# A change to a kernel

A Trainium2 kernel in raw Bass. Each change is traced through the code before it is run; then its result is given, and at the end why.

## The inputs

From the reference program:

~~~python
D_MODEL = 2048
BATCH = 1
SEQ = 256
DEPTH = 1
HEAD_DIM = 128
D_MIX = D_MODEL
GLA_HEADS = D_MIX // 2 // HEAD_DIM
GLA_DK = HEAD_DIM // 2
GLA_DV = HEAD_DIM
GLA_RANK = 16
GLA_TAU = 16.0
GLA_CHUNK = 64
FOX_HEADS = D_MIX // 4 // HEAD_DIM
FOX_BLOCK = 128
MEM_HEADS = 4
MEM_TOKENS = 256
N_OUT_HEADS = GLA_HEADS + FOX_HEADS + MEM_HEADS
D_FF = 4 * D_MODEL
EPS = 1e-6
N_MEM = 256
NSA_HEADS = 16
NSA_GROUPS = 4
NSA_HPG = NSA_HEADS // NSA_GROUPS
HEAD_DIM_2 = 64
NSA_WIDTH = NSA_HEADS * HEAD_DIM_2
KV_WIDTH = NSA_GROUPS * HEAD_DIM_2
CMP_LEN = 32
CMP_STRIDE = 16
CMP_HID = 2 * HEAD_DIM_2
SEL_BLK = 64
SEL_TOPN = 16
WIN = 512
Q_BLK = 128
FORCE_SCORE = 1e4
POOL_WINDOWS = (2, 4, 8, 16)
POOL_GROUPS = 4
POOL_WIDTH = D_MODEL // 2
POOL_GW = POOL_WIDTH // POOL_GROUPS
REL_BUCKETS = 32
REL_MAX_DIST = 2048
X_HEADS = 4
X_HEAD_DIM = 128
X_WIDTH = X_HEADS * X_HEAD_DIM
D_FF_2 = -(-8 * D_MODEL // (3 * 256)) * 256
_drawn_inputs = setup_inputs
def setup_inputs(seed=0):
    out = dict(first_inputs(seed))
    for name, value in second_inputs(seed + 1).items():
        if name != "x":
            out[name + "_2"] = value
    return out
def setup_inputs(seed=0):
    import zlib
    import numpy as np
    out = dict(_drawn_inputs(seed))
    spreads = {}
    factors = {'fox_q_norm_g': 8.0,
     'fox_k_norm_g': 8.0,
     'mem_norm_g': 6.809,
     'mem_q_norm_g': 8.0,
     'mem_k_norm_g': 8.0,
     'out_norm_g': 4.692,
     'mlp_norm_g': 2.924,
     'ln_ffn_post_2': 12.813,
     'cmp_pe_2': 16.68,
     'rel_bias_2': 7.553,
     'ln_mix_pre_2': 8.0,
     'ln_mix_post_2': 8.0,
     'ln_x_pre_2': 8.0,
     'ln_x_post_2': 8.0,
     'ln_mem_2': 8.0,
     'ln_ffn_pre_2': 3.119,
     'pool_scale_2': 8.0}
    for name, (base, spread) in spreads.items():
        noise = np.random.default_rng([zlib.crc32(name.encode()), seed]).standard_normal(out[name].shape)
        drawn = base * np.exp(spread * noise) if base else spread * noise
        out[name] = __import__('jax').numpy.asarray(drawn.astype(out[name].dtype))
    for name, factor in factors.items():
        out[name] = (out[name] * factor).astype(out[name].dtype)
    return out
~~~

## The kernel

This version passes the check below. Parts that the changes do not touch are left out, as marked.

~~~python
from contextlib import ExitStack
import numpy as np
import concourse.bass as bass
from concourse import mybir
F32 = mybir.dt.float32
F32R = mybir.dt.float32r
U32 = mybir.dt.uint32
BF16 = mybir.dt.bfloat16
ACT = mybir.ActivationFunctionType
ALU = mybir.AluOpType
AX = mybir.AxisListType.X
P = 128
S = 256
SB = S // P
D = 2048
KB = D // P
NT = 512
# ... lines 18 to 22 left out
HD = 128
# ... lines 24 to 31 left out
T1 = IN1 // NT
TAIL1 = IN1 - T1 * NT
# ... lines 34 to 37 left out
NQ, NKV, NGL = 0, 1024, 2560
# ... lines 39 to 42 left out
TAIL2 = IN2 - T2 * NT
# ... lines 44 to 50 left out
def shape_constants():
    j, i = np.arange(P)[:, None], np.arange(P)[None, :]
    ident = (j == i).astype(np.float32)
# ... lines 54 to 78 left out
C_ID, C_BLK = 0, P
# ... lines 80 to 83 left out
def hybrid_blocks_kernel(nc, a, c_base, c_bands, c_hot, out):
    es = ExitStack()
    with es:
# ... lines 87 to 96 left out
        def sem(name):
            return es.enter_context(nc.semaphore(name))
# ... lines 99 to 106 left out
        proj1 = sb("proj1", [P, SB, IN1], at=proj_at)
        proj2 = sb("proj2", [P, SB, IN2])
# ... lines 109 to 176 left out
        x2hi = sb("x2hi", [P, KB, S], F32R, at=proj_at + 24576)
        x2lo = sb("x2lo", [P, KB, S], F32R, at=proj_at + 40960)
# ... lines 179 to 183 left out
        ident = base[:, C_ID:C_ID + P]
        blkmask = base[:, C_BLK:C_BLK + 8]
        ps_a = es.enter_context(nc.psum_tensor("ps_a", [P, 4 * NT], F32))
        ps_b = es.enter_context(nc.psum_tensor("ps_b", [P, 4 * NT], F32))
        def bank(n):
            t = ps_a if n < 4 else ps_b
            return t[:, (n % 4) * NT:(n % 4 + 1) * NT]
# ... lines 191 to 195 left out
        hi_done, lo_done, pe_half, evicted = sem("hi_done"), sem("lo_done"), sem("pe_half"), sem("evicted")
        ld = {n: sem(f"ld_{n}") for n in ("ident", "gains", "gains2", "base", "gw2", "hot", "rel",
# ... lines 198 to 205 left out
        a_log, a_max, a_exp, a_pps, a_psb, a_o, a_out = (
# ... lines 207 to 213 left out
        ns = {n: sem("nsa_" + n) for n in ("rel", "tp", "tpsb", "flip", "bias", "dup", "t1", "t1s", "tk", "xpe", "t2", "t2_act", "t2_dve",
                                           "hid", "gelu", "hidr", "kv", "kvs", "log", "sub", "exp", "p", "pps", "psb",
                                           "oc", "cmp", "gate", "yps", "ysb", "pool", "pooled", "pool_hi", "vdup")}
        nb = {n: sem("branch_" + n) for n in ("logits", "max", "exp", "diag", "pt", "pt_act", "pt_dve", "pv", "y", "hi", "lo")}
# ... lines 218 to 220 left out
        seg = {}
# ... lines 222 to 245 left out
        def _(sp):
# ... lines 247 to 275 left out
            def tail(name, w, cols, n):
                c = seg[name][0]
                load(c, w[:, cols:cols + n].rearrange("(k p) n -> p k n", p=P),
                     raw[:, c % SLOTS].rearrange("p k n -> p (k n)")[:, 0:KB * n].rearrange("p (k n) -> p k n", n=n))
# ... lines 280 to 411 left out
        def _(act):
# ... lines 413 to 419 left out
            act.dma_start(base[:, 0:P], c_base[:, 0:P]).then_inc(ld["ident"], 16)
# ... lines 421 to 440 left out
            def evict(t, q_end, dst, n):
# ... lines 442 to 446 left out
                ins.then_inc(evicted, 1)
# ... lines 448 to 485 left out
            def tail(name, n):
                c0, q0, t0 = seg[name]
                for k in range(2):
                    hi(q0 + k, 0, chunk=c0, kn_=n)
            def square_sums(n):
# ... lines 491 to 493 left out
                elif n == 2:
                    act.wait_ge(evicted, seg["mlp"][2])
# ... lines 496 to 519 left out
            def enter(quads, name, free=None, halves=8, first=None, early=False, ahead_=3):
# ... lines 521 to 526 left out
                def ahead(k):
                    if k + 4 < halves:
                        hi(q0 + k + 4, 0, chunk=c0 + (k + 4) // 2)
# ... lines 530 to 578 left out
            def attn_rows(n, ps, q_scale, k_scale):
# ... lines 580 to 582 left out
                nc.scalar.activation(k[:].rearrange("p x s -> p (x s)"), ps[:, 1024:2048], ACT.Copy, scale=k_scale
                                     ).then_inc(a_tsb, 1)
            def exps(n, causal, ps=None):
                for half_ in range(2):
                    act.wait_ge(a_max, 2 * n + half_ + 1)
                    for y in range(4 * half_, 4 * half_ + 4):
                        keys = P if causal and y % 2 == 0 else S
                        src = pr[:, y, 0:keys] if causal else ps[:, y * S:(y + 1) * S]
# ... lines 591 to 593 left out
            def probs(n, ps):
                act.wait_ge(a_pps, n + 1)
                copy(pt[:, 0:4], ps[:, 0:1024].rearrange("p (x k n) -> p x k n", k=2, n=P)).then_inc(a_psb, 1)
            def head_squares(heads, src, col, blocks=range(SB)):
# ... lines 598 to 600 left out
                for b in blocks:
                    for hh in range(heads):
                        y = 16 * b + col + hh
                        ins = nc.scalar.activation(head_junk[:, b * heads + hh], src(hh, b), ACT.Square, accum_out=s_oss[:, y:y + 1])
                ins.then_inc(o_sq, 1)
            squared = []
            attn_rows(0, ps_b, gain2_t[:, G_FQ:G_FQ + 1], gain2_t[:, G_FK:G_FK + 1])
# ... lines 608 to 619 left out
            act.wait_ge(evicted, seg["wout"][2])
            nc.scalar.activation(proj1[:, :, GG:GG + 1024], proj1[:, :, GG:GG + 1024], ACT.Silu).then_inc(gate_done, 1)
            nc.scalar.activation(proj1[:, :, FG:FG + 512], proj1[:, :, FG:FG + 512], ACT.Sigmoid).then_inc(gate_done, 1)
            nc.scalar.activation(proj1[:, :, MG:MG + 512], proj1[:, :, MG:MG + 512], ACT.Sigmoid).then_inc(gate_done, 1)
            exps(0, True)
            decay(2)
            probs(0, ps_a)
            decay(3)
            act.wait_ge(a_o, 1)
            head_squares(4, lambda hh, b: ps_a[:, (2 * hh + b) * HD:(2 * hh + b + 1) * HD], 8)
            decay(4)
            attn_rows(1, ps_a, gain2_t[:, G_MQ:G_MQ + 1], gain2_t[:, G_MK:G_MK + 1])
# ... lines 632 to 635 left out
            exps(1, False, ps_a)
            probs(1, ps_a)
            act.wait_ge(gla["o"], 1)
            head_squares(8, lambda hh, b: ps_b[:, b * 1024 + hh * HD:b * 1024 + (hh + 1) * HD], 0, range(1))
            head_std(1)
            act.wait_ge(a_o, 2)
            head_squares(4, lambda hh, b: ps_a[:, (2 * hh + b) * HD:(2 * hh + b + 1) * HD], 12)
            head_std(2)
            enter("o", "wout")
# ... lines 645 to 649 left out
            linear("wout", 1, 2)
            for hh in range(NSA_H):
                act.wait_ge(ld["toep"], 16)
                act.dma_start(flip[:, hh], bass.AP(toep_dram.tensor, hh * 512, [[1, P], [1, S]])).then_inc(ld["flip"], 16)
            linear("wout", 2, 4)
            enter("n3", "mlp", q_end("wout"), early=True)
            square_sums(2)
            c0, q0, _ = seg["mlp"]
            def up_rows(g, i=None):
# ... lines 659 to 665 left out
                for b in range(SB):
                    nc.scalar.activation(g_row[:, b], bank(b), ACT.Relu, scale=s_rstd[:, b:b + 1]).then_inc(silu_done, 1)
# ... lines 668 to 671 left out
            def up_hi(g, i=None, base_=0):
                more = 0 if i is None else i
                act.wait_ge(u_tps, base_ + g + 1 + more)
                copy(uhi[:].rearrange("p k (b n) -> p b k n", b=SB),
                     ps_b[:, 1024:2048].rearrange("p (b k n) -> p b k n", b=SB, k=4)).then_inc(u_hi, 1)
# ... lines 677 to 701 left out
            act.wait_ge(evicted, seg["in2"][2] + 6)
# ... lines 703 to 706 left out
            tail("tail2", TAIL2)
            act.wait_ge(pe_half, q_end("tail2"))
# ... lines 709 to 714 left out
            act.wait_ge(evicted, seg["special"][2])
            nc.scalar.activation(gates, gates, ACT.Sigmoid).then_inc(ns["gate"], 1)
            act.wait_ge(ns["t1"], 1)
            for n in range(2):
                nc.scalar.activation(nqt[:, 4 * n:4 * n + 4].rearrange("p x s -> p (x s)"), ps_b[:, n * 1024:(n + 1) * 1024], ACT.Copy,
                                     scale=HD2 ** -0.5).then_inc(ns["t1s"], 1)
            act.wait_ge(ns["t2"], 1)
            copy(nkt[:, 0:2].rearrange("p g r s -> p (g r s)"), ps_b[:, 0:1024]).then_inc(ns["t2_act"], 1)
# ... lines 723 to 726 left out
            for n in range(2):
                c = slice(NM + n * D, NM + (n + 1) * D)
                nc.scalar.activation(proj2[:, :, c], proj2[:, :, c], ACT.Sigmoid).then_inc(merge_gate, 1)
            act.wait_ge(ns["hid"], 1)
            act.wait_ge(ns["hidr"], 1)
            for kv in range(2):
                nc.scalar.activation(hid[:, kv, :, 0:N_CMP], bank(4 + kv)[:, 0:NSA_G * N_CMP].rearrange("p (g n) -> p g n", n=N_CMP),
                                     ACT.Gelu_apprx_tanh).then_inc(ns["gelu"], 1)
            act.wait_ge(ns["yps"], 1)
            copy(yt[:, 0:4].rearrange("p x s -> p (x s)"), ps_a[:, 0:1024]).then_inc(ns["ysb"], 1)
# ... lines 737 to 767 left out
            m2 = {20 + 2 * j: (lambda j=j: hi_group("m2", j, x2hi)) for j in range(4)}
            m2[28] = lambda: square_sums(4)
            rest = linear("mixo", 0, 4, lambda t, tile, q: post_squares(tile, q), opened=8, behind=m2)
# ... lines 771 to 792 left out
            some("xv", 0, 2)
            evict(seg["xq"][2], q_end("xq"), lambda b: qx[:, b], 5)
            some("xv", 2, 4)
            attn_rows(2, ps_b, HD ** -0.5, 1.0)
            some("xv", 4, 8)
            exps(2, False, ps_b)
            ahead_of("xo")
            evict(seg["xv"][2], q_end("xv"), lambda b: xkv[:, b, 512:1024], 4)
            probs(2, ps_b)
            load_sqrt()
            enter("xo", "xo", q_end("xv"), halves=2)
# ... lines 804 to 811 left out
            def gate_rows(g, i=None):
# ... lines 813 to 819 left out
                for b in range(SB):
                    nc.scalar.activation(g_row[:, b], bank(b), ACT.Silu, scale=s_rstd[:, b:b + 1]).then_inc(silu_done, 1)
# ... lines 822 to 850 left out
        def _(pool):
            def load_rows(n, rows_, src):
                for j in range(4):
# ... lines 854 to 857 left out
                    pool.dma_start(rows_[:, :, c], a[src][0].rearrange("(b p) d -> p b d", p=P)[:, :, c]).then_inc(norm_loaded[n][j], 16)
# ... lines 859 to 864 left out
            normed = (proj1[:, :, FQ:FQ + 512], proj1[:, :, FK:FK + 512], mkv[:, :, 0:512], proj1[:, :, MQ:MQ + 512])
            pool.wait_ge(hn["rstd"], 1)
            for n, v in enumerate(normed):
                for b in range(SB):
                    rows_ = v[:, b].rearrange("p (h d) -> p h d", d=HD)
                    ins = G.tensor_tensor(rows_, rows_, s_hrstd[:, 8 * n + 4 * b:8 * n + 4 * b + 4].unsqueeze(2).to_broadcast([P, 4, HD]), ALU.mult)
                if n % 2:
                    ins.then_inc(hn["rows"], 1)
            pool.wait_ge(pe_half, seg["wout"][1])
# ... lines 874 to 901 left out
            for b in range(SB):
                pool.wait_ge(fx["over"], b + 1)
                ins = G.tensor_tensor(fox_mix[:, b], fox_mix[:, b], proj1[:, b, FG:FG + 512], ALU.mult)
# ... lines 905 to 908 left out
        def _(dve):
# ... lines 910 to 930 left out
            def linear(name, first, last, evict=None, kchunks=4, opened=0, behind={}):
# ... lines 932 to 934 left out
                for k in range(first * n, last * n):
                    if k >= opened:
                        lo(q0 + k, chunk=c0 + k // 2)
                    if k in behind:
                        behind[k]()
# ... lines 940 to 951 left out
            def looped(name, pairs, odd, proj):
                c0, q0, t0 = seg[name]
                def out_of(t, col):
                    for b in range(SB):
                        ins = V.tensor_scalar(proj[:, b, col], bank(2 * ((t0 + t) % 2) + b), s_rstd[:, b:b + 1], None, ALU.mult)
                    ins.then_inc(evicted, 1)
# ... lines 958 to 971 left out
                last = 2 * pairs - 1
                if odd:
                    for k in range(8):
                        lo(q0 + 16 * pairs + k, chunk=c0 + 8 * pairs + k // 2)
                        if k == 2:
                            dve.wait_ge(pe_half, q0 + 16 * pairs)
# ... lines 978 to 988 stand in the diff
                V.tensor_copy(stage_t[0:n, 0, 0:S], bank(2 * (t0 % 2))[0:n, 0:S]).then_inc(tail_sb, 1)
                dve.wait_ge(tail_ps, nth)
                for b in range(SB):
                    ins = V.tensor_scalar(proj[:, b, c1:c1 + n], bank(2 * (t0 % 2) + 1)[:, b * n:(b + 1) * n], s_rstd[:, b:b + 1], None, ALU.mult)
                ins.then_inc(evicted, 1)
# ... lines 994 to 1003 left out
            def turned_rows(quads, j, gain):
                t0 = QUADS[quads][0]
                for k in range(2 * j, 2 * j + 2):
# ... lines 1007 to 1010 left out
                    ps = bank(4 + (t0 + k + 2) % 4)
                    if gain is None:
                        ins = V.tensor_copy(stage_t[:, (t0 + k) % 2], ps)
                    else:
                        ins = V.tensor_tensor(stage_t[:, (t0 + k) % 2].rearrange("p (k n) -> p k n", n=P),
                                              ps.rearrange("p (k n) -> p k n", n=P),
# ... lines 1017 to 1026 left out
            def enter(quads, name, gain=None, halves=8, first=None, rows_of=None, late=False,
# ... lines 1028 to 1040 left out
                def ahead(k):
                    if k + 4 < halves:
                        lo(q0 + k + 4, chunk=c0 + (k + 4) // 2)
# ... lines 1044 to 1058 left out
                opening(n // 2, halves, begin, ahead)
            def post_gained(n):
                def evict(t, tile):
                    dve.wait_ge(ld["gain"], 16 * (n + 1))
                    for b in range(SB):
                        dve.wait_ge(post_sq, SB * (4 * n + t) + b + 1)
                        ins = V.tensor_tensor(ybuf[:, b, t * NT:(t + 1) * NT], bank(2 * (tile % 2) + b),
                                              post_gain[:, t * NT:(t + 1) * NT], ALU.mult)
                    ins.then_inc(evicted, 1)
# ... lines 1068 to 1082 left out
            link(V.tensor_copy(gain_t[:], bank(7)[:, 0:P]))
            link(V.tensor_copy(gain2_t[:], bank(7)[:, P:P + 16]))
# ... lines 1085 to 1092 left out
            def in1_out(pos, col):
                for b in range(SB):
                    ins = V.tensor_scalar(proj1[:, b, col], bank(2 * ((t0 + pos) % 2) + b), s_rstd[:, b:b + 1], None, ALU.mult)
                ins.then_inc(evicted, 1)
# ... lines 1097 to 1108 left out
            with dve.Fori(3, T1 // 2 - 1) as i:
# ... lines 1110 to 1116 left out
            def products(x, y, width, out_):
                for b in range(SB):
                    for hh in range(512 // width):
                        c = slice(hh * width, (hh + 1) * width)
                        ins = V.tensor_tensor_reduce(squares[:, b, c], x[:, b, c], y[:, b, c], 1.0, 0.0, ALU.mult, ALU.add,
                                                     accum_out=out_[:, b * (512 // width) + hh:b * (512 // width) + hh + 1])
                link(ins)
            fq, fk, mq, gq, gk = (proj1[:, :, c:c + 512] for c in (FQ, FK, MQ, GQ, GK))
# ... lines 1125 to 1127 left out
            for k in range(16):
                kk = 8 * (T1 - 2) + k
# ... lines 1130 to 1135 left out
                if k == 4:
                    dve.wait_ge(gla["tps"], 1)
                    V.tensor_scalar(gqt[:].rearrange("p x s -> p (x s)"), ps_b[:, 0:1024], GLA_DK ** -0.5, None, ALU.mult)
                if k == 5:
                    V.tensor_copy(gkt[:].rearrange("p x s -> p (x s)"), ps_b[:, 1024:2048]).then_inc(gla["tsb"], 1)
                if k == 7:
                    V.tensor_scalar(s_hss, s_hss, 1.0 / HD, EPS, ALU.mult, ALU.add).then_inc(hn["var"], 1)
                    dve.wait_ge(gla["gaps"], 1)
                    V.tensor_copy(gat[:], bank(4)[0:GLA_RANK, 0:S]).then_inc(gla["gat"], 1)
                    V.tensor_scalar(fct[:, 0], bank(5)[0:4, 0:S], fbias[:, 0:1], None, ALU.add).then_inc(fx["z"], 1)
# ... lines 1146 to 1148 left out
                if k == 11:
                    dve.wait_ge(gla["zps"], 1)
                    link(V.tensor_tensor(gl[:], ps_b[:, 1024:2048].rearrange("p (x s) -> p x s", s=S),
# ... lines 1152 to 1155 left out
            def log_decays():
                dve.wait_ge(gla["ln"], 1)
                link(V.scalar_tensor_tensor(gl[:], gl[:], 0.0, gz[:], ALU.min, ALU.subtract))
                for x in range(4):
                    ins = V.tensor_tensor_scan(gbt[:, x], g_ones[:], gl[:, x], 0.0, ALU.mult, ALU.add)
                ins.then_inc(gla["b"], 1)
                dve.wait_ge(fx["ln"], 1)
                link(V.scalar_tensor_tensor(fct[:, 0], fct[:, 0], 0.0, fct[:, 1], ALU.min, ALU.subtract))
                link(V.tensor_tensor_scan(fct[:, 2], g_ones[0:4, :], fct[:, 0], 0.0, ALU.mult, ALU.add))
                link(V.tensor_copy(fc_parts[:, 0], fct[:, 2]))
                link(V.tensor_tensor(fct[:, 3], fct[:, 2], fc_parts[:, 0], ALU.subtract))
                link(V.tensor_copy(fc_parts[:, 1], fct[:, 3]))
# ... lines 1168 to 1176 stand in the diff
            for b in range(SB):
                ins = V.tensor_tensor(att[:].rearrange("p (x b t) n -> p x b t n", b=SB, t=2)[:, :, b],
                                      ident.unsqueeze(1).unsqueeze(1).to_broadcast([P, 4, 2, P]),
                                      s_diag[:, 8 * b:8 * b + 8].rearrange("p (x t) -> p x t", t=2).unsqueeze(3).to_broadcast([P, 4, 2, P]),
                                      ALU.mult)
            V.memset(gqe[:], 0.0).then_inc(gla["att0"], 1)
# ... lines 1183 to 1193 left out
            def scores(l):
                dve.wait_ge(gla["s"], l + 1)
                ps = ps_b[:, (l % 2) * 1024:(l % 2 + 1) * 1024]
                if l == 7:
                    V.tensor_copy(att10[:], ps.rearrange("p (y n) -> p y n", n=P)).then_inc(gla["att"], 1)
# ... lines 1199 to 1203 left out
                V.copy_predicated(att[:].rearrange("p y (m t) -> p y m t", t=2 * w)[:, :, :, w:],
                                  m.rearrange("p (m t) -> p m t", t=2 * w)[:, :, w:].unsqueeze(1).to_broadcast([P, 16, P // (2 * w), w]),
                                  ps.rearrange("p (y m t) -> p y m t", y=16, t=w)).then_inc(gla["att"], 1)
            def maxima(n, ps, causal):
                dve.wait_ge(a_log, n + 1)
                for half_ in range(2):
                    c = slice(4 * half_, 4 * half_ + 4)
                    if causal:
                        for y in range(4 * half_, 4 * half_ + 4):
                            b = y % 2
                            keys = S if b else P
                            ins = V.tensor_tensor_reduce(pr[:, y, 0:keys], ps[:, y * S:y * S + keys],
                                                         base[:, C_CAUSAL + b * S:C_CAUSAL + b * S + keys], 1.0, 3 * NEG, ALU.add, ALU.max,
                                                         accum_out=s_max[:, y:y + 1])
                    else:
                        ins = V.reduce_max(s_max[:, c], ps[:, half_ * 1024:(half_ + 1) * 1024].rearrange("p (y k) -> p y k", k=S), axis=AX)
                    link(ins)
                    V.tensor_scalar(s_neg[:, c], s_max[:, c], -1.0, None, ALU.mult).then_inc(a_max, 1)
            def probs(n, ps):
                dve.wait_ge(a_pps, n + 1)
                V.tensor_copy(pt[:, 4:8], ps[:, 1024:2048].rearrange("p (x k n) -> p x k n", k=2, n=P)).then_inc(a_psb, 1)
# ... lines 1225 to 1241 left out
            def turned_probs(n, ps):
                dve.wait_ge(a_pps, n + 1)
                V.tensor_copy(pt[:, 4:8], ps[:, 1024:2048].rearrange("p (x k n) -> p x k n", k=2, n=P)).then_inc(a_psb, 1)
            maxima(0, ps_a, True)
            for l in range(8):
# ... lines 1247 to 1249 left out
                if l == 2:
                    link(head_weights(0))
                    turned_probs(0, ps_a)
                if l == 3:
                    dve.wait_ge(a_o, 1)
                    dve.wait_ge(o_sq, 1)
                    V.tensor_copy(fox_o[:].rearrange("p b (h d) -> p h b d", d=HD),
                                  ps_a[:, 0:1024].rearrange("p (h b d) -> p h b d", b=SB, d=HD)).then_inc(a_out, 1)
                    head_var(0)
                if l == 5:
                    maxima(1, ps_a, False)
            scores(7)
            turned_probs(1, ps_a)
# ... lines 1263 to 1266 left out
            link(V.tensor_copy(second.rearrange("p h d -> p (h d)"), ps_b[:, 1024:2048]))
            for hh in range(GLA_H):
                o = second[:, hh]
                ins = V.tensor_tensor_reduce(o, o, ps_b[:, 1024 + hh * HD:1024 + (hh + 1) * HD], 1.0, 0.0, ALU.mult, ALU.add, accum_out=s_oss[:, 16 + hh:17 + hh])
# ... lines 1271 to 1273 left out
            def head_out(n):
                for b in range(SB):
                    if n < 8:
                        src, g = ps_b[:, b * 1024 + n * HD:b * 1024 + (n + 1) * HD], GG + n * HD
                    else:
                        src, g = ps_a[:, (2 * (n - 12) + b) * HD:(2 * (n - 12) + b + 1) * HD], MG + (n - 12) * HD
                    y = 16 * b + n
                    ins = V.scalar_tensor_tensor(mix[:, b, n * HD:(n + 1) * HD], src, s_orstd[:, y:y + 1], proj1[:, b, g:g + HD],
# ... lines 1282 to 1295 left out
            enter("o", "wout", gain_t[:, G_OUT:G_OUT + 16], late=True)
            def add_to(dst, sem_):
                def evict(t, tile):
                    for b in range(SB):
                        ins = V.tensor_tensor(dst[:, b, t * NT:(t + 1) * NT], dst[:, b, t * NT:(t + 1) * NT],
                                              bank(2 * (tile % 2) + b), ALU.add)
# ... lines 1302 to 1307 left out
            V.tensor_copy(toep[:], bank(4)[0:16, :]).then_inc(ns["tpsb"], 1)
            linear("wout", 0, 3, add_to(h, evicted), opened=8)()
            for n in range(8):
                dve.wait_ge(ns["flip"], n + 1)
                V.tensor_copy(bias[:, 2 * n:2 * n + 2].rearrange("p h k -> p (h k)"), bank(4 + n % 4)).then_inc(ns["bias"], 1)
            rest_wout = linear("wout", 3, 4, add_to(h, evicted))
            enter("n3", "mlp", gain_t[:, G_MLP:G_MLP + 16], first=rest_wout, early=True)
            row_scale(2)
            def up_lo(g, i=None, base_=0):
                more = 0 if i is None else i
                dve.wait_ge(u_hi, base_ + g + 1 + more)
                V.tensor_tensor(ulo[:].rearrange("p k (b n) -> p b k n", b=SB),
                                ps_b[:, 1024:2048].rearrange("p (b k n) -> p b k n", b=SB, k=4),
                                uhi[:].rearrange("p k (b n) -> p b k n", b=SB).bitcast(F32), ALU.subtract).then_inc(u_lo, 1)
            def down_add(dst, t, q, i=None, per=16, first=False, n0=0, banks=2):
# ... lines 1323 to 1325 left out
                for b in range(SB):
                    ps = bank(banks + 2 * (t % 2) + b)
                    d = dst[:, b, t * NT:(t + 1) * NT]
                    ins = V.tensor_copy(d, ps) if first else V.tensor_tensor(d, d, ps, ALU.add)
# ... lines 1330 to 1368 left out
            before = looped("in2", T2 // 2, True, proj2)
# ... lines 1370 to 1373 left out
            tail(2, "tail2", TAIL2, before, proj2, T2 * NT)
            dve.wait_ge(pe_half, q_end("tail2"))
# ... lines 1376 to 1382 left out
            for kv in range(2):
                rawt = ps_a[:, kv * 1024:(kv + 1) * 1024].rearrange("p (g s) -> p g s", s=S)
# ... lines 1385 to 1393 left out
            V.tensor_copy(nkt[:, 2:4].rearrange("p g r s -> p (g r s)"), ps_b[:, 1024:2048]).then_inc(ns["t2_dve"], 1)
# ... lines 1395 to 1400 left out
            V.tensor_copy(yt[:, 4:8].rearrange("p x s -> p (x s)"), ps_a[:, 1024:2048]).then_inc(ns["ysb"], 1)
            dve.wait_ge(ns["kv"], 1)
            for t in range(2):
                V.tensor_copy(kcbd[t * HD2:(t + 1) * HD2, :, t], bank(6)[t * HD2:(t + 1) * HD2, 0:64].rearrange("p (g n) -> p g n", n=16))
            for g2 in range(2):
                ins = V.tensor_tensor(vbd[:, g2], bank(7)[:, g2 * HD2:(g2 + 1) * HD2].unsqueeze(1).to_broadcast([P, 8, HD2]),
# ... lines 1407 to 1409 left out
            lg = bank(4).rearrange("p (b h n) -> p b h n", b=SB, n=16)
# ... lines 1411 to 1428 left out
            V.tensor_copy(pct[:].rearrange("p b x n -> p (b x n)"), bank(5)).then_inc(ns["psb"], 1)
            dve.wait_ge(ns["pool"], 1)
            V.tensor_tensor(yt[:], ps_a[:, :].rearrange("p (x s) -> p x s", s=S),
                            gain2_t[:, G_POOL:G_POOL + 8].unsqueeze(2).to_broadcast([P, 8, S]), ALU.mult).then_inc(ns["pooled"], 1)
            def branch_maxima(x):
                if x >= 2:
                    dve.wait_ge(nb["pt"], 2 * (x - 1))
                for t in range(2):
                    dve.wait_ge(nb["logits"], 2 * x + t + 1)
# ... lines 1438 to 1446 left out
            def weights(x):
# ... lines 1448 to 1455 left out
                V.tensor_tensor(diag[:, x % 2], ident.unsqueeze(1).to_broadcast([P, 8, P]),
# ... lines 1457 to 1475 left out
            V.tensor_copy(cmp_o[:].rearrange("p x s -> p (x s)"), ps_a[:, :]).then_inc(ns["cmp"], 1)
# ... lines 1477 to 1495 left out
            def merge(t, tile):
                br, n = t % 2, t // 2
                for b in range(SB):
                    dst = mix[:, b, n * NT:(n + 1) * NT]
                    gv = proj2[:, b, NM + br * D + n * NT:NM + br * D + (n + 1) * NT]
                    if br == 0:
                        ins = V.tensor_tensor(dst, bank(2 * (tile % 2) + b), gv, ALU.mult)
                    else:
                        ins = V.tensor_tensor(gv, bank(2 * (tile % 2) + b), gv, ALU.mult)
                ins.then_inc(evicted, 1)
                if br == 1:
                    dve.wait_ge(evicted, tile + 1)
                    for b in range(SB):
                        dst = mix[:, b, n * NT:(n + 1) * NT]
                        ins = V.tensor_tensor(dst, dst, proj2[:, b, NM + D + n * NT:NM + D + (n + 1) * NT], ALU.add)
# ... lines 1511 to 1514 left out
            m2.update({20 + 2 * j: (lambda j=j: lo_group("m2", j, x2hi, x2lo)) for j in range(4)})
            m2[28] = lambda: row_scale(4)
            rest = linear("mixo", 0, 4, post_gained(0), opened=8, behind=m2)
# ... lines 1518 to 1546 left out
            some("xv", 0, 8)
            maxima(2, ps_b, False)
            ahead_of("xo")
            probs(2, ps_b)
            dve.wait_ge(a_o, 3)
            for b in range(SB):
                ins = V.tensor_tensor(mix[:, b, 0:512].rearrange("p (h d) -> p h d", d=HD),
                                      ps_b[:, 0:1024].rearrange("p (h b d) -> p h b d", b=SB, d=HD)[:, :, b],
# ... lines 1555 to 1563 left out
            def up_rows(g, i=None):
# ... lines 1565 to 1569 left out
                for b in range(SB):
                    ins = V.scalar_tensor_tensor(u_row[:, b], bank(2 + b), s_rstd[:, b:b + 1], g_row[:, b], ALU.mult, ALU.mult)
# ... lines 1572 to 1626 left out
        def _(pe):
            mm = nc.tensor.matmul
            def half(q, banks, kbs, first, last, cols=NT, i=None, halves=0, xh=None, xl=None):
# ... lines 1630 to 1636 left out
                for j, kb in enumerate(kbs):
                    for b in range(SB):
                        o = bank(banks[b])[:, 0:cols]
# ... lines 1640 to 1644 left out
            def free(t, i=None, tiles=0):
                if t >= 2:
                    pe.wait_ge(evicted, t - 1 + (0 if i is None else i * tiles))
            def tile(name, t, kchunks=4, kb0=0, i=None, tiles=0, halves=0, ahead=None, behind={}, x=(None, None)):
                c0, q0, t0 = seg[name]
                g = t0 + t
                free(g, i, tiles)
                n = 2 * kchunks
                for k in range(n):
                    if k == n - 2 and ahead is not None:
                        ahead()
                    half(q0 + t * n + k, (2 * (g % 2), 2 * (g % 2) + 1), (kb0 + 2 * k, kb0 + 2 * k + 1), k == 0, k == n - 1,
                         i=i, halves=halves, xh=x[0], xl=x[1])
                    if k in behind:
                        behind[k]()
            def looped(name, pairs):
                tile(name, 1)
# ... lines 1662 to 1671 stand in the diff
                    w0, w1_ = (w[:, q % 4].rearrange("p k n -> p (k n)")[:, 0:8 * n].rearrange("p (k n) -> p k n", n=n) for w in (whi, wlo))
                    for j in range(8):
                        x0, x1 = xhi[:, 8 * k + j], xlo[:, 8 * k + j]
                        mm(o, w0[:, j], x0, start=k == 0 and j == 0, stop=False)
# ... lines 1676 to 1682 stand in the diff
            def turn_group(quads, src, ready, j):
                t0 = QUADS[quads][0]
                ready(j)
                for k in range(2 * j, 2 * j + 2):
                    b, kb = quad_dst(quads, k)
                    if t0 + k >= 4:
                        pe.wait_ge(t_y, t0 + k - 3)
                    o = bank(4 + (t0 + k + 2) % 4)
                    for m in range(4):
                        ins = nc.tensor.transpose(o[:, m * P:(m + 1) * P], src[:, b, (kb + m) * P:(kb + m + 1) * P], ident)
                    ins.then_inc(t_ps, 1)
            def enter(quads, name, src, ready, halves=8, early=False):
# ... lines 1695 to 1699 left out
                def first_half(k):
# ... lines 1701 to 1703 left out
                    elif k == 0:
                        pe.wait_ge(evicted, tile0)
# ... lines 1706 to 1710 left out
            pe.wait_ge(ld["ident"], 16)
            pe.wait_ge(ld["gains"], 16 * 8)
            nc.tensor.transpose(bank(7)[:, 0:P], gains[:], ident).then_inc(gain_ps, 1)
            pe.wait_ge(ld["gains2"], 16 * 6)
            nc.tensor.transpose(bank(7)[:, P:P + 16], gains2[:], base[0:16, C_ID:C_ID + 16]).then_inc(gain_ps, 1)
# ... lines 1716 to 1719 left out
            tile("memkv", 1, ahead=lambda: turn_group("n2", h, loaded(1), 0))
# ... lines 1721 to 1724 left out
            with pe.Fori(2, T1 // 2 - 1) as i:
# ... lines 1726 to 1728 left out
            def gla_rows():
                for n, col in enumerate((GQ, GK)):
                    for x in range(4):
                        for b in range(SB):
                            ins = nc.tensor.transpose(ps_b[:, n * 1024 + x * S + b * P:n * 1024 + x * S + (b + 1) * P],
                                                      proj1[:, b, col + x * P:col + (x + 1) * P], ident)
                ins.then_inc(gla["tps"], 1)
            def decay_rows():
                pe.wait_ge(gla["tsb"], 1)
                for n, (col, rank) in enumerate(((GA, GLA_RANK), (FF, 4))):
                    for b in range(SB):
                        ins = nc.tensor.transpose(bank(4 + n)[0:rank, b * P:(b + 1) * P], proj1[:, b, col:col + rank], ident)
                ins.then_inc(gla["gaps"], 1)
            def decays():
                pe.wait_ge(gla["gat"], 1)
                pe.wait_ge(ld["gw2"], 32)
                for x in range(4):
                    ins = mm(ps_b[:, 1024 + x * S:1024 + (x + 1) * S], gw2[:, x * P:(x + 1) * P], gat[:], start=True, stop=True)
                ins.then_inc(gla["zps"], 1)
            def transposes_of(ps, qs, ks):
                for n, src in enumerate((qs, ks)):
                    for x in range(4):
                        for b in range(SB):
                            ins = nc.tensor.transpose(ps[:, n * 1024 + x * S + b * P:n * 1024 + x * S + (b + 1) * P],
                                                      src[:, b, x * P:(x + 1) * P], ident)
                ins.then_inc(a_tps, 1)
            def fox_rows():
                pe.wait_ge(hn["rows"], 1)
                pe.wait_ge(gla["z"], 1)
                transposes_of(ps_b, proj1[:, :, FQ:FQ + 512], proj1[:, :, FK:FK + 512])
            between = {3: gla_rows, 6: decay_rows, 9: decays, 14: fox_rows}
            for t in range(T1 - 2, T1):
                free(t0 + t)
                for k in range(8):
# ... lines 1763 to 1770 stand in the diff
                if l >= 2:
                    pe.wait_ge(gla["att"], l - 1)
                q, k = gqe[:, l % 2], gke[:, l % 2]
                for x in range(4):
                    c = (l % 2) * 1024 + x * S
                    if l == 7:
                        ins = mm(ps_b[:, c:c + S], k[:, x, 0:P], q[:, x].rearrange("p t n -> p (t n)"), start=True, stop=True)
                        continue
                    for b in range(SB):
                        ins = mm(ps_b[:, c + b * P:c + (b + 1) * P], k[:, x, b * P:(b + 1) * P], q[:, x, :, b * 64:(b + 1) * 64],
                                 start=True, stop=True)
                ins.then_inc(gla["s"], 1)
            def gla_out():
                for b in range(SB):
                    pe.wait_ge(gla["att"], 7 + b)
                    for hh in range(GLA_H):
                        x, t = hh // 2, hh % 2
                        o = ps_b[:, b * 1024 + hh * P:b * 1024 + (hh + 1) * P]
                        ins = mm(o, att[:, (x * SB + b) * 2 + t], proj1[:, b, GV + hh * P:GV + (hh + 1) * P], start=True, stop=b == 0)
# ... lines 1790 to 1798 stand in the diff
                        o = ps[:, y * S:y * S + keys]
                        q, k = (qt1, kt1) if n < 2 else (qt, kt)
                        ins = mm(o, q[:, hh, b * P:(b + 1) * P], k[:, hh, 0:keys], start=True, stop=not forget)
                        if forget:
                            one = base[0:4, C_SEL:C_ALL].bitcast(BF16)[:, hh * (S + P):(hh + 1) * (S + P)]
                            for part in range(3):
# ... lines 1805 to 1811 stand in the diff
                    for k in range(1 if causal and y % 2 == 0 else 2):
                        ins = nc.tensor.transpose(ps[:, y * S + k * P:y * S + (k + 1) * P], pr[:, y, k * P:(k + 1) * P], ident)
                ins.then_inc(a_pps, 1)
            def weigh(ps, n, v, causal):
                pe.wait_ge(a_psb, 2 * (n + 1))
                for y in range(8):
                    last = 0 if causal and y % 2 == 0 else 1
                    for k in range(last + 1):
                        ins = mm(ps[:, y * HD:(y + 1) * HD], pt[:, y, k], v(y // 2, k), start=k == 0, stop=k == last)
# ... lines 1821 to 1827 stand in the diff
            level(2)
            weigh(ps_a, 0, lambda hh, k: proj1[:, k, FV + hh * HD:FV + (hh + 1) * HD], True)
            level(3)
            pe.wait_ge(a_out, 1)
# ... lines 1832 to 1838 stand in the diff
            turn(ps_a, 1, False)
            gla_out()
            weigh(ps_a, 1, lambda hh, k: mkv[:, k, 512 + hh * HD:512 + (hh + 1) * HD], False)
            enter("o", "wout", mix, lambda j: pe.wait_ge(o_rows, 4))
            pe.wait_ge(ld["hot"], 16)
            pe.wait_ge(ns["rel"], 1)
            pe.wait_ge(t_y, sum(QUADS["o"]))
            mm(bank(4)[0:16, :], relt[0:33, :], hot[0:33, 0:512], start=True, stop=True).then_inc(ns["tp"], 1)
            tile("wout", 1)
            tile("wout", 2)
            pe.wait_ge(ns["tpsb"], 1)
            pe.wait_ge(ld["flip"], 16 * NSA_H)
            for n in range(8):
                if n >= 4:
                    pe.wait_ge(ns["bias"], n - 3)
                mm(bank(4 + n % 4), hot[:, 512:512 + P], flip[:, 2 * n:2 * n + 2].rearrange("p h k -> p (h k)"),
                   start=True, stop=True).then_inc(ns["flip"], 1)
            def added(j):
                pe.wait_ge(ns["bias"], 8)
                pe.wait_ge(evicted, seg["wout"][2] + j + 1)
            tile("wout", 3, ahead=lambda: turn_group("n3", h, added, 0))
# ... lines 1860 to 1866 left out
            def u_transposes(g, i=None, base_=0):
# ... lines 1868 to 1871 left out
                for b in range(SB):
                    for j in range(4):
                        ins = nc.tensor.transpose(ps_b[:, 1024 + (b * 4 + j) * P:1024 + (b * 4 + j + 1) * P],
                                                  u_row[:, b, j * P:(j + 1) * P], ident)
# ... lines 1876 to 1882 left out
            def mlp_downs(q, g, i=None, ahead=None):
                more = 0 if i is None else i
                pe.wait_ge(u_lo, g + 1 + more)
                for t in range(4):
                    if t == 3 and ahead is not None:
                        ahead()
# ... lines 1889 to 1903 left out
            mlp_downs(q0 + k0, ng - 2)
            pe.wait_ge(d_add, 4 * (ng - 1))
            u_transposes(ng - 1)
            def downs_added(j):
                pe.wait_ge(d_add, 4 * ng if j else 4 * (ng - 1) + 1)
            mlp_downs(q0 + k0 + 8, ng - 1, ahead=lambda: turn_group("n4", h, downs_added, 0))
# ... lines 1910 to 1916 stand in the diff
                    for g in range(NSA_G):
                        for b in range(SB):
                            c = ((2 * g + n) if swap else (4 * n + g)) * S + b * P
                            ins = nc.tensor.transpose(ps[:, c:c + P], kdup[:, b, kind, g].rearrange("p x d -> p (x d)"), ident)
# ... lines 1921 to 1931 stand in the diff
            pe.wait_ge(ns["t2_act"], 1)
            for kv in range(2):
                pe.wait_ge(sp_loaded[kv], 16)
                for l in range(CMP_LEN // 2):
                    w = raw[:, (special0 + kv) % SLOTS].rearrange("p k n -> p (k n)")[:, l * P:(l + 1) * P]
                    ins = mm(bank(4 + kv)[:, 0:NSA_G * N_CMP], w, xpe[:, kv, l].rearrange("p g n -> p (g n)"),
# ... lines 1938 to 1941 left out
            for x in range(8):
                for b in range(SB):
                    ins = mm(ps_a[:, x * S:(x + 1) * S], proj2[:, b, NU + x * P:NU + (x + 1) * P], band[:, b, x // 2],
# ... lines 1945 to 1948 left out
            mm(bank(6)[:, 0:64], cw2[:, 0:2].rearrange("p x d -> p (x d)"), hid[:, 0].rearrange("p g n -> p (g n)"), start=True, stop=True)
            for g2 in range(2):
                ins = mm(bank(7)[:, g2 * HD2:(g2 + 1) * HD2], hidr[:, g2].rearrange("p x n -> p (x n)"), cw2[:, 2],
# ... lines 1952 to 1954 left out
            for b in range(SB):
                for x in range(8):
                    ins = mm(bank(4)[:, (b * 8 + x) * 32:(b * 8 + x + 1) * 32], nqt[:, x, b * P:(b + 1) * P],
# ... lines 1958 to 1962 left out
            for x in range(8):
                g = x // 2
                for k in range(2):
                    ins = mm(ps_a[:, x * S:(x + 1) * S], wp[:, g, k, (x % 2) * P:(x % 2 + 1) * P], yt[:, 2 * g + k],
# ... lines 1967 to 1969 left out
            for b in range(SB):
                for g2 in range(2):
                    ins = nc.tensor.transpose(bank(5)[:, (b * 2 + g2) * P:(b * 2 + g2 + 1) * P],
                                              pc[:, b, 8 * g2:8 * g2 + 8].rearrange("p h n -> p (h n)"), ident)
            ins.then_inc(ns["pps"], 1)
            def branch_qk(x):
# ... lines 1976 to 1979 left out
                for t in range(2):
# ... lines 1981 to 1983 left out
                    mm(pair_bank(x)[:, c + 2 * S:c + 3 * S], nqt[r, x, 0:P], nkt[r, x // 2, :, 0:P], start=True, stop=True
                       ).then_inc(nb["logits"], 1)
# ... lines 1986 to 1988 left out
            for x in range(8):
                ins = mm(ps_a[:, x * S:(x + 1) * S], vbd[:, x // 4, 2 * (x % 4):2 * (x % 4) + 2].rearrange("p h d -> p (h d)"),
                         pct[:, :, x // 4], start=True, stop=True)
            ins.then_inc(ns["oc"], 1)
            for x in range(8):
                if x < 7:
                    branch_qk(x + 1)
                ps = pair_bank(x)
                pe.wait_ge(nb["diag"], x + 1)
                for r in range(2):
                    for t in range(2):
                        for b in range(SB):
                            for k in range(b + 1):
                                c = r * 512 + t * S + b * P if k == 0 else 1024 + r * 512 + t * P
                                ins = mm(ps[:, c:c + P], branch_prob(x, t, r, b)[:, k * P:(k + 1) * P],
# ... lines 2004 to 2007 left out
                o = ps[:, 0:512]
# ... lines 2009 to 2024 left out
            tile("br", 7, 2, 8, ahead=lambda: turn_group("y1", mix, merged, 0))
            enter("y1", "mixo", mix, merged, early=True)
            tile("mixo", 1)
            tile("mixo", 2, behind={2 * j + 1: (lambda j=j: turn_group("m2", mix, loaded(2), j)) for j in range(4)})
# ... lines 2029 to 2032 left out
            tile("xk", 0, x=(x2hi, x2lo), behind={4 + j: (lambda j=j: turn_group("n5", h, residual_rows, j)) for j in range(4)})
            c0, q0, t0 = seg["xq"]
            free(t0)
            for k in range(8):
                if k % 2 == 0:
                    pe.wait_ge(t_lo, QUADS["n5"][0] + k + 2)
                half(q0 + k, (2 * (t0 % 2), 2 * (t0 % 2) + 1), (2 * k, 2 * k + 1), k == 0, k == 7)
# ... lines 2040 to 2046 stand in the diff
            enter("xo", "xo", mix, lambda j: pe.wait_ge(a_out, 2), halves=2)
            for t in range(1, 4):
                tile("xo", t, 1)
            enter("n6", "ffn", h, lambda j: pe.wait_ge(post_done, 8 + 2 * (j + 1)))
            c0, q0, _ = seg["ffn"]
            gbase, sbase, dbase = D_FF // NT, 2 * (D_FF // NT), 4 * (D_FF // NT)
# ... lines 2053 to 2102 left out
~~~

## The check

Each version is built for the chip and then run in the instruction-level simulator with its race detector on. The run must end, and the outputs must be finite and agree with the reference within bounds. A version can fail by a data race, a semaphore race, a deadlock, NaN or inf, wrong values, a read of memory that it has not written, or a refusal by the build. The simulator fills memory that was never written with NaN and refuses most reads of bytes that still belong to an earlier tile.

## Change 1, to the kernel above

~~~diff
--- before.py
+++ after.py
@@ -978,11 +978,13 @@
                             out_of(last, slice(last * NT, (last + 1) * NT))
                     last += 1
                 return q0 + 8 * (last + 1), lambda: out_of(last, slice(last * NT, (last + 1) * NT))
-            def tail(nth, name, n, before, proj, c1):
+            def tail(nth, name, n, before, proj, c1, ahead=None):
                 c0, q0, t0 = seg[name]
                 for k in range(2):
                     lo(q0 + k, chunk=c0, kn_=n)
                 q, out_of = before
+                if ahead is not None:
+                    ahead()
                 dve.wait_ge(pe_half, q)
                 out_of()
                 dve.wait_ge(pe_half, q0 + 2)
@@ -1168,9 +1170,8 @@
                 link(V.tensor_tensor(fct[:, 2], fct[:, 3], fc_parts[:, 1], ALU.subtract))
                 V.tensor_copy(fc_parts[:, 2], fct[:, 2]).then_inc(fx["c"], 1)
             def last_out():
-                log_decays()
                 in1_out(T1 - 1, cols(IN1_LAST[1]))
-            tail(1, "tail1", TAIL1, (q0 + 8 * T1, last_out), proj1, T1 * NT)
+            tail(1, "tail1", TAIL1, (q0 + 8 * T1, last_out), proj1, T1 * NT, ahead=log_decays)
             dve.wait_ge(pe_half, q_end("tail1"))
             dve.wait_ge(ld["base"], 16)
             link(V.tensor_scalar(s_diag, s_diag, GLA_DK ** -0.5, None, ALU.mult))
@@ -1662,10 +1663,10 @@
                 with pe.Fori(1, pairs) as i:
                     tile(name, 0, i=i, tiles=2, halves=16)
                     tile(name, 1, i=i, tiles=2, halves=16)
-            def tail(nth, name, n):
+            def tail(name, n):
                 c0, q0, t0 = seg[name]
                 free(t0)
-                o, rows_ = bank(2 * (t0 % 2))[0:n, 0:S], bank(2 * (t0 % 2) + 1)
+                o = bank(2 * (t0 % 2))[0:n, 0:S]
                 for k in range(2):
                     q = q0 + k
                     pe.wait_ge(lo_done, q + 1)
@@ -1676,7 +1677,9 @@
                         mm(o, w1_[:, j], x0, start=False, stop=False)
                         ins = mm(o, w0[:, j], x1, start=False, stop=k == 1 and j == 7)
                     ins.then_inc(pe_half, 1)
+            def turn_tail(nth, name, n):
                 pe.wait_ge(tail_sb, nth)
+                rows_ = bank(2 * (seg[name][2] % 2) + 1)
                 for b in range(SB):
                     ins = nc.tensor.transpose(rows_[:, b * n:(b + 1) * n], stage_t[0:n, 0, b * P:(b + 1) * P], base[0:n, C_ID:C_ID + n])
                 ins.then_inc(tail_ps, 1)
@@ -1763,8 +1766,7 @@
                     half(q0 + 8 * t + k, (2 * ((t0 + t) % 2), 2 * ((t0 + t) % 2) + 1), (2 * k, 2 * k + 1), k == 0, k == 7)
                     if 8 * (t - T1 + 2) + k in between:
                         between[8 * (t - T1 + 2) + k]()
-            tail(1, "tail1", TAIL1)
-            pe.wait_ge(evicted, seg["wout"][2])
+            tail("tail1", TAIL1)
             def level(l):
                 pe.wait_ge(gla["q"], l + 1)
                 pe.wait_ge(gla["k"], l + 1)
@@ -1790,9 +1792,9 @@
                         if b:
                             ins = mm(o, att10[:, hh], proj1[:, 0, GV + hh * P:GV + (hh + 1) * P], start=False, stop=True)
                     ins.then_inc(gla["o"], 1)
-            def logits(ps, n, forget):
+            def logits(ps, n, forget, heads=range(4)):
                 pe.wait_ge(a_tsb, n + 1)
-                for hh in range(4):
+                for hh in heads:
                     for b in range(SB):
                         y = 2 * hh + b
                         keys = P if forget and b == 0 else S
@@ -1805,7 +1807,7 @@
                                 c = fc_parts[:, part]
                                 mm(o, c[:, b * P:(b + 1) * P], one[:, 0:keys], start=False, stop=False)
                                 ins = mm(o, one[:, S:S + P], c[:, 0:keys], start=False, stop=part == 2)
-                ins.then_inc(a_log, 1)
+                return ins
             def turn(ps, n, causal):
                 pe.wait_ge(a_exp, n + 1)
                 for y in range(8):
@@ -1821,7 +1823,12 @@
                 ins.then_inc(a_o, 1)
             pe.wait_ge(fx["c"], 1)
             pe.wait_ge(ld["base"], 16)
-            logits(ps_a, 0, True)
+            assert seg["tail1"][2] % 2 == 0
+            pe.wait_ge(evicted, seg["tail1"][2])
+            logits(ps_a, 0, True, (2, 3))
+            turn_tail(1, "tail1", TAIL1)
+            pe.wait_ge(evicted, seg["wout"][2])
+            logits(ps_a, 0, True, (0, 1)).then_inc(a_log, 1)
             level(0)
             level(1)
             turn(ps_a, 0, True)
@@ -1832,7 +1839,7 @@
             pe.wait_ge(hn["rows"], 2)
             transposes_of(ps_a, proj1[:, :, MQ:MQ + 512], mkv)
             level(4)
-            logits(ps_a, 1, False)
+            logits(ps_a, 1, False).then_inc(a_log, 1)
             level(5)
             level(6)
             level(7)
@@ -1910,7 +1917,13 @@
             enter("n4", "in2", h, downs_added, early=True)
             looped("in2", T2 // 2)
             tile("in2", T2 - 1)
-            tail(2, "tail2", TAIL2)
+            tail("tail2", TAIL2)
+            for x in range(8):
+                for b in range(SB):
+                    ins = nc.tensor.transpose(ps_b[:, x * S + b * P:x * S + (b + 1) * P],
+                                              proj2[:, b, NQ + x * P:NQ + (x + 1) * P], ident)
+            ins.then_inc(ns["t1"], 1)
+            turn_tail(2, "tail2", TAIL2)
             pe.wait_ge(evicted, seg["special"][2])
             def dup_transposes(ps, kinds, swap):
                 for n, kind in enumerate(kinds):
@@ -1921,11 +1934,6 @@
                 return ins
             pe.wait_ge(ns["dup"], 2)
             dup_transposes(ps_a, (0, 1), False).then_inc(ns["tk"], 1)
-            for x in range(8):
-                for b in range(SB):
-                    ins = nc.tensor.transpose(ps_b[:, x * S + b * P:x * S + (b + 1) * P],
-                                              proj2[:, b, NQ + x * P:NQ + (x + 1) * P], ident)
-            ins.then_inc(ns["t1"], 1)
             pe.wait_ge(ns["t1s"], 2)
             dup_transposes(ps_b, (2, 3), True).then_inc(ns["t2"], 1)
             pe.wait_ge(ns["xpe"], 1)
@@ -2040,7 +2048,7 @@
             def rows_turned():
                 pe.wait_ge(evicted, seg["xv"][2])
                 transposes_of(ps_b, qx, xkv)
-            tile("xv", 0, x=(x2hi, x2lo), behind={1: rows_turned, 3: lambda: logits(ps_b, 2, False)})
+            tile("xv", 0, x=(x2hi, x2lo), behind={1: rows_turned, 3: lambda: logits(ps_b, 2, False).then_inc(a_log, 1)})
             turn(ps_b, 2, False)
             pe.wait_ge(evicted, seg["xo"][2])
             weigh(ps_b, 2, lambda hh, k: xkv[:, k, 512 + hh * HD:512 + (hh + 1) * HD], False)
~~~

### Trace

1. Hunks in order.
 - DVE `tail` gains `ahead`, called after both `lo` calls and before `dve.wait_ge(pe_half, q)`.
 - `last_out` loses `log_decays()`, which becomes tail1's `ahead` (gl, gbt, fct, fc_parts; `gla["b"]`, `fx["c"]`).
 - PE `tail` keeps only the matmuls. `turn_tail` takes the `tail_sb` wait, the transposes and `tail_ps`.
 - After tail1 the wait on `evicted` for wout is removed at once and returns later.
 - `logits` gains `heads` and returns `ins` instead of incrementing `a_log`.
 - Logits 0 is split: heads 2,3, then `turn_tail`, then heads 0,1.
 - Logits 1 and 2 get an outside `.then_inc(a_log, 1)`.
 - In tail2 the NQ transposes into ps_b with `ns["t1"]` move before `turn_tail(2, ...)`, the special wait, the dup wait and `tk`.

2. Tile numbers. The projection 1 widths are GLA 512+512+1024+1024+16, fox 4*512+4 and mem 512+512, in total 6164. So T1 = 12 and TAIL1 = 20. With two memkv tiles ahead (1024 columns), in1 begins at 2, its last tile is 13, tail1 is 14 and wout is 15. The seg lines are left out, but the new `assert seg["tail1"][2] % 2 == 0` agrees with 14. Tile 13 uses banks 2*(13%2) = 2 and 3. Tail1 uses bank 0 for the product and bank 1 for the turned rows.

3. Do logits of heads 2,3 touch a bank still in use? They write `ps[:, y * S:...]` with y = 4..7, columns 1024 to 2047, which are banks 2 and 3. The last reader is `in1_out(T1 - 1, ...)` on tile 13, whose `ins.then_inc(evicted, 1)` makes 14. PE waits `evicted >= seg["tail1"][2]` = 14. DVE's next PSUM read is the stage copy from bank 0, and after it bank 1. Those are different banks from 2 and 3, so no collision arises.

4. Heads 0,1 write columns 0 to 1023, banks 0 and 1. Bank 0 is read by `V.tensor_copy(stage_t...)` and bank 1 by the tail's tensor_scalar pair, which increments `evicted` to 15. PE waits for 15 first. The turned rows go to bank 1 after `tail_sb >= 1`. Bank 1's earlier tile 12 was freed by `free(14)`, which is `evicted >= 13`. The two engines never share bank 0 or 1 unordered.

5. Is there a cycle around the tail? DVE does lo, lo, log_decays (`fx["c"]`), waits pe_half for in1's end, in1_out (evicted 14), waits pe_half q0+2, stage copy (tail_sb 1), then waits tail_ps 1. PE does tile 13, the tail1 halves (needing lo_done, issued before log_decays), waits fx["c"], base and evicted 14, logits (2,3) with `a_tsb >= 1`, waits tail_sb 1, and raises tail_ps. Each wait is met by an earlier step of the other.
 `a_tsb` comes from ACT's `attn_rows(0, ps_b, ...)`, which stands before ACT's wait on evicted 15; its own source is fox_rows at k = 14, ahead of tail1. The printed waits form no loop. The issue point of the remaining base DMA is left out, as are ACT's lines after attn_rows.

6. Does log_decays before `wait_ge(pe_half, q)` lose protection? Its inputs are covered by its own waits on `gla["ln"]` and `fx["ln"]`. The DVE sequence is otherwise unchanged: it stood between the same `lo` calls and in1_out before. So a new hang would need an Ln on ACT that waits for in1's eviction 14, and the old order had log_decays before that eviction too. The lost guard is the end of tile 13's matmuls. Those read xhi, xlo and weight halves, and no printed line puts gl, gbt, fct or fc_parts there. The allocation lines are left out. PE's fox_rows at k = 14 reads proj1, which log_decays does not write.

7. fc_parts is read earlier than before. `fx["c"]` rides on the write of fc_parts[:, 2], and the writes of parts 0 and 1 are linked before it. PE waits `fx["c"] >= 1` and `ld["base"] >= 16` before heads 2,3. `qt1` and `kt1` come under a_tsb, which is raised on the second ACT copy. ScalarE is FIFO, and the wait value is the same as before. These reads are written in time.

8. Accumulation state. The Trainium skill's PSUM page says a first_mm clears the whole bank's bits over the written quadrants. Two y groups share a bank, but each runs start to stop before the next opens. The split falls on bank edges: 2,3 first, then 0,1. The tail's transposes fall between closed groups. No open partial sum is lost.

9. a_log count. Logits 0 once on heads 0,1, logits 1 once, logits 2 once: 1, 2, 3, matching `dve.wait_ge(a_log, n + 1)`. The increment sits on the last matmul. The TensorE page of the Trainium skill says matmuls complete in program order, so value 1 also covers heads 2,3. Level(0) still follows the wait for 15.

10. Tail2: are the NQ columns written? The q width is 1024, so the moved transposes read proj2 columns 0 to 1023, tiles 0 and 1 of in2. No new wait precedes them. Inside `tail`, `free(t0)` waits `evicted >= t0 - 1`, so every in2 tile but the last is out. The shown `out_of` uses `slice(last * NT, ...)`, natural column order. T2 is far above 2, since NKV alone reaches column 2560. The data is there, unless an omitted line edits q in place afterwards; none printed does.

11. Is ps_b free there? Its last printed use is `enter("n4", "in2", ...)`, turning rows into banks 4 to 7. These are copied out to stage_t by DVE before the x halves the in2 matmuls read can exist, and the first in2 tile consumed them all. The in2 and tail2 products use banks 0 to 3. The next writer, dup_transposes(ps_b), still waits `ns["t1s"] >= 2`, and ACT's reads wait `ns["t1"]`. That closes both ends.

12. t1 now no longer implies that `tk` is done. ACT still waits `evicted >= seg["special"][2]` before writing nqt, so turn_tail and its eviction are done. nqt could run beside the tk transposes. A conflict would need nqt to share bytes with kdup, and kdup is still read by the kinds (2, 3) transposes after nqt is written, in both versions. Its placement is not printed.

13. turn_tail(2) waits tail_sb 2. DVE's copy needs only pe_half q0+2, raised by `tail` before the NQ transposes, so there is no cycle. Its rows bank `2 * (t0 % 2) + 1` is the one DVE reads. Operands are the old ones: f32 SBUF inputs, PSUM output, identity base[0:n]. All three logits callers and both tail callers match the new signatures.

14. Weighing. The riskiest new access is the write of banks 2 and 3 by logits heads 2,3 while the tail is still in flight; it is closed by `pe.wait_ge(evicted, seg["tail1"][2])`. Next is the unguarded-looking read of proj2 q, closed by `free(t0)` in `tail`. The remaining doubt is aliasing in omitted allocation lines for log_decays' buffers and nqt. The forecast is a pass.

Verdict before the run: it passes the check (chance of passing: 83 in 100).

### Result

The version passed the check.

## Why change 1 passed

A near version deadlocked:

~~~text
DeadlockException: Deadlock detected!
simulate(): machine quiescent with 58 timeline(s) still parked — deadlock:
  core 0 I-10781: parked on SemWait { wait: SyncWait { sync_type: semaphore, id: 146, ant_name: Some("att_exp"), wait_mode: sem_ge_imm, wait_value: Some(3), wait_reg: None }, receive_overhead_ns: 29 }
  core 0 I-12390:
~~~

From that version to this one:

~~~diff
--- before.py
+++ after.py
@@ -2049,5 +2049,5 @@
                 pe.wait_ge(evicted, seg["xv"][2])
                 transposes_of(ps_b, qx, xkv)
-            tile("xv", 0, x=(x2hi, x2lo), behind={1: rows_turned, 3: lambda: logits(ps_b, 2, False)})
+            tile("xv", 0, x=(x2hi, x2lo), behind={1: rows_turned, 3: lambda: logits(ps_b, 2, False).then_inc(a_log, 1)})
             turn(ps_b, 2, False)
             pe.wait_ge(evicted, seg["xo"][2])
~~~

The change moves the increment out of `logits`: `ins.then_inc(a_log, 1)` becomes `return ins`, so every complete set of logits needs one increment at its call. `maxima` waits with `dve.wait_ge(a_log, n + 1)`, so it needs 1, 2 and 3. Set 0 is now issued in two calls, and only `logits(ps_a, 0, True, (0, 1))` increments. The Trainium skill's TensorE page says matmuls complete in program order, so that increment also covers heads 2 and 3. Set 1 increments at its own call, and set 2 through `lambda: logits(ps_b, 2, False).then_inc(a_log, 1)`.

The near version differs only in that lambda, which lacks the increment. There `a_log` stops at 2 and `maxima(2, ps_b, False)` never starts. `exps(2, False, ps_b)` then gets no further `a_max`, and `turn(ps_b, 2, False)` parks at `pe.wait_ge(a_exp, n + 1)`. That is the message's `att_exp` wait with value 3. The line that increments `a_exp` is left out, so that link is likely.

The early PSUM writes hold too: heads 2 and 3 fill banks 2 and 3 after `pe.wait_ge(evicted, seg["tail1"][2])`, and heads 0 and 1 fill banks 0 and 1 after `pe.wait_ge(evicted, seg["wout"][2])`. The deciding rule, that each awaited value needs its increment, comes from the code.

The trace in hindsight. The forecast was right. Step 9 decided it: it counted one `a_log` increment for each of the three sets, which is exactly what the near version breaks. Steps 3 and 4 closed the early bank writes.

Step 13 is false in "All three logits callers": four calls are printed, because set 0 has two; three of them increment.

Steps 2, 5, 6, 11 and 12 leaned in part on left-out lines: the tile numbers, the base DMA, the placement of the decay buffers, other users of `ps_b`, and the placement of `nqt`. The pass settles these doubts for the simulator only; a chip run was not run.

To carry over. When a helper stops incrementing a semaphore and returns its last instruction instead, visit every call, lambdas included, and recount the increments against each awaited value.
